# A change to a kernel

A Trainium2 kernel in Tile. Each change is traced through the code before it is run; then its result is given, and at the end why.

## The inputs

From the reference program:

~~~python
D_MODEL = 1024
BATCH = 1
SEQ = 256
DEPTH = 2
GRID_W = 64
CTX_LEN = 256
MIX_WIDTH = D_MODEL
FNET_WIDTH = MIX_WIDTH // 2
FNET_GROUPS = 4
FNET_GROUP_DIM = FNET_WIDTH // FNET_GROUPS
GLA_WIDTH = MIX_WIDTH - FNET_WIDTH
GLA_HEADS = 4
GLA_DV = GLA_WIDTH // GLA_HEADS
GLA_DK = GLA_DV // 2
GLA_QK = GLA_HEADS * GLA_DK
GATE_RANK = 16
GATE_NORMALIZER = 16.0
GLA_CHUNK = 64
D_FF = 2816
N_EXPERTS = 8
TOP_K = 2
EXPERT_FF = 3584
N_DENSE = (DEPTH + 1) // 2
N_MOE = DEPTH // 2
EPS = 1e-6
SPLIT_POINTS = (FNET_WIDTH,
                FNET_WIDTH + GLA_QK,
                FNET_WIDTH + 2 * GLA_QK,
                FNET_WIDTH + 2 * GLA_QK + GLA_WIDTH,
                FNET_WIDTH + 2 * GLA_QK + 2 * GLA_WIDTH,
                FNET_WIDTH + 2 * GLA_QK + 2 * GLA_WIDTH + GATE_RANK)
IN_WIDTH = FNET_WIDTH + 2 * GLA_QK + 2 * GLA_WIDTH + 2 * GATE_RANK
kernel_name = 'hybrid_fnet_gla_moe_dit'
_drawn_inputs = setup_inputs
def setup_inputs(seed: int = 0) -> dict:
    key = jax.random.key(seed)
    ks = jax.random.split(key, 26)
    nrm = lambda k, shape, s: jax.random.normal(k, shape, jnp.float32) * s
    D = D_MODEL
    return {
        'x': nrm(ks[0], (BATCH, SEQ, D), 1.0),
        'c': nrm(ks[1], (BATCH, D), 1.0),
        'ctx': nrm(ks[2], (BATCH, CTX_LEN, D), 1.0),
        'c_ctx': nrm(ks[3], (D,), 1.0),
        'w_mod': nrm(ks[4], (DEPTH, D, 6 * D), 0.5 * D ** -0.5),
        'b_mod': nrm(ks[5], (DEPTH, 6 * D), 0.02),
        'norm_mix_w': 1.0 + nrm(ks[6], (DEPTH, D), 0.02),
        'norm_ffn_w': 1.0 + nrm(ks[7], (DEPTH, D), 0.02),
        'w_in': nrm(ks[8], (DEPTH, D, IN_WIDTH), D ** -0.5),
        'w_gate_f': nrm(ks[9], (DEPTH, GATE_RANK, GLA_QK), GATE_RANK ** -0.5),
        'b_gate_f': nrm(ks[10], (DEPTH, GLA_QK), 0.5),
        'w_gate_b': nrm(ks[11], (DEPTH, GATE_RANK, GLA_QK), GATE_RANK ** -0.5),
        'b_gate_b': nrm(ks[12], (DEPTH, GLA_QK), 0.5),
        'gla_norm_w': 1.0 + nrm(ks[13], (DEPTH, GLA_DV), 0.02),
        'w_out': nrm(ks[14], (DEPTH, MIX_WIDTH, D), MIX_WIDTH ** -0.5),
        'ffn_w1': nrm(ks[15], (N_DENSE, D, D_FF), D ** -0.5),
        'ffn_w3': nrm(ks[16], (N_DENSE, D, D_FF), D ** -0.5),
        'ffn_w2': nrm(ks[17], (N_DENSE, D_FF, D), D_FF ** -0.5),
        'router_w': nrm(ks[18], (N_MOE, D, N_EXPERTS), D ** -0.5),
        'moe_w1': nrm(ks[19], (N_MOE, N_EXPERTS, D, EXPERT_FF), D ** -0.5),
        'moe_w3': nrm(ks[20], (N_MOE, N_EXPERTS, D, EXPERT_FF), D ** -0.5),
        'moe_w2': nrm(ks[21], (N_MOE, N_EXPERTS, EXPERT_FF, D), EXPERT_FF ** -0.5),
        'final_norm_w': 1.0 + nrm(ks[22], (D,), 0.02),
    }
def setup_inputs(seed=0):
    import zlib
    import numpy as np
    out = dict(_drawn_inputs(seed))
    spreads = {}
    factors = {'norm_mix_w': 4.62, 'norm_ffn_w': 3.311, 'gla_norm_w': 8.0, 'final_norm_w': 2.83}
    for name, (base, spread) in spreads.items():
        noise = np.random.default_rng([zlib.crc32(name.encode()), seed]).standard_normal(out[name].shape)
        drawn = base * np.exp(spread * noise) if base else spread * noise
        out[name] = __import__('jax').numpy.asarray(drawn.astype(out[name].dtype))
    for name, factor in factors.items():
        out[name] = (out[name] * factor).astype(out[name].dtype)
    return out
~~~

## The kernel

This version passes the check below. Parts that the changes do not touch are left out, as marked.

~~~python
import math
from contextlib import ExitStack
import numpy as np
import concourse.bass as bass
import concourse.tile as tile
from concourse import mybir
from concourse._compat import with_exitstack
F32 = mybir.dt.float32
F32R = mybir.dt.float32r
BF = mybir.dt.bfloat16
I32 = mybir.dt.int32
U32 = mybir.dt.uint32
AF = mybir.ActivationFunctionType
OP = mybir.AluOpType
PSUM = bass.MemoryType.PSUM
D = 1024
L = 256
KB = 8
DFF = 2816
NFB = DFF // 128
NE = 8
EFF = 3584
EPS = 1e-6
LEVELS = [1, 2, 4, 8, 16, 32, 64]
NRM, NHM, NLM, AHI, ALO = 12, 3, 2, 2, 1
LATER = 250
MA = 2
NHB = 4
TURNS = (128, 64, 128, 64, 128, 64, 128, 64)
# ... lines 30 to 35 stand in the diff
    ident = np.eye(128)
    tri1 = i[:, None] <= i[None, :]
    sq = np.stack([ident, np.ones((128, 128)), tri1], 1)
    masks = []
    for h in LEVELS:
        m = ((i[:, None] // (2 * h)) == (i[None, :] // (2 * h))) & ((i[:, None] // h) != (i[None, :] // h))
        masks.append(m)
    masks = np.stack(masks, 1).astype(np.int32)
    l = np.arange(L)
    ang = 2 * np.pi * ((l[:, None] * l[None, :]) % L) / L
    dl = np.concatenate([np.cos(ang), np.sin(ang)], 1).reshape(2, 128, 512).transpose(1, 0, 2)
    ang = 2 * np.pi * ((i[:, None] * i[None, :]) % 128) / 128
    s = 1.0 / math.sqrt(L * 128)
    dd = np.stack([np.cos(ang) * s, -np.sin(ang) * s], 1)
    f = np.float32
    i8 = np.arange(8)
    rt = np.concatenate([(i8[None, :] < i8[:, None]).reshape(-1), np.arange(1, 129), RANKS, TURNS, i8, 1024 * (i8 == 0)])
    return {
# ... lines 54 to 60 left out
def hybrid_kernel(ctx: ExitStack, tc: tile.TileContext, a: dict, out: bass.AP, dbg=None, upto="end"):
# ... lines 62 to 66 left out
    consts = ctx.enter_context(tc.tile_pool(name="consts", bufs=1))
# ... lines 68 to 87 left out
    def place_of(x, n, keep=False):
        if x in places:
            make, again = places[x].pop(0)
            if again and not keep:
                places[x].append((make, again - 1))
# ... lines 93 to 111 left out
    def split_unit(u, place=None):
        raw, shape = u
        with tc.high_priority():
            hi, lo = place or (place_of("hi", raw.shape[1]), place_of("lo", raw.shape[1]))
            ins = nc.scalar.activation(hi, raw, AF.Copy).ins
            behind(ins, W.pop("after", None))
            if place is None:
                W["last"] = ins
            nc.vector.tensor_tensor(lo, raw, hi.bitcast(F32), op=OP.subtract)
        return [x.rearrange("p (a b) -> p a b", a=shape[0]) for x in (hi, lo)]
    def wsrc(w2d, r0, nb, c0, cols):
        return w2d[r0:r0 + nb * 128, c0:c0 + cols].rearrange("(k p) c -> p k c", p=128)
    def mm3(ps, lh, ll, rh, rl, start, stop):
        nc.tensor.matmul(ps, lh, rh, start=start, stop=False)
        nc.tensor.matmul(ps, lh, rl, start=False, stop=False)
        nc.tensor.matmul(ps, ll, rh, start=False, stop=stop)
    tables = {"now": None, "load": None, "users": []}
    def behind(ins, other):
        if other is not None:
            tc.add_manual_dep(ins, other.name, mybir.DependencyInfo(mybir.DependencyClass.NoSync,
                                                                    mybir.DependencyReason.DATA))
    class InOrder:
        def __init__(self, engine):
            self.engine, self.last = engine, None
        def __getattr__(self, name):
            def call(*args, **kw):
                r = getattr(self.engine, name)(*args, **kw)
                behind(r.ins, self.last)
                self.last = r.ins
                return r
            return call
    dv, av = InOrder(nc.vector), InOrder(nc.scalar)
    def table_for(func):
        want = "silu_and_others" if func == AF.Silu else "natural_log_exp_and_others"
        if tables["load"] is None or tables["now"] != want:
# ... lines 147 to 150 left out
    def table_act(dst, src, func, **kw):
# ... lines 152 to 154 left out
        tables["users"].append(ins)
    def table_av(dst, src, func):
        table_for(func)
        ins = av.activation(dst, src, func).ins
        behind(ins, tables["load"])
        tables["users"].append(ins)
    cols = consts.tile([128, 56], F32, name="cols")
    nc.scalar.dma_start(cols, a["k_cols"])
# ... lines 163 to 168 left out
    ident, ones, tri1 = (sqc[:, j, :] for j in range(3))
# ... lines 170 to 178 left out
    pcol = cols[:, 16:50]
    cs = consts.tile([128, 16], F32, name="cs")
    cst = mx0.tile([128, KB, 32], F32, name="cst", tag="ch0")
# ... lines 182 to 192 left out
    for s in range(2):
        xs = mx0.tile([128, 2, D], F32, name="xs", tag=("ul", "gs")[s])
        for t in range(2):
            xin.append(xs[:, t, :])
    def rstd_of(ss, pool, first=None):
        y = pool.tile([128, 1], F32, name="rsy", tag="rsy", bufs=4)
        v = pool.tile([128, 1], F32, name="rsv", tag="rsv", bufs=4)
        bias = epsc if first is None else first
        table_act(y, ss, AF.Ln, scale=1.0 / D, bias=bias)
        nc.vector.scalar_tensor_tensor(v, ss, 1.0 / D, bias, op0=OP.mult, op1=OP.add)
        table_act(y, y, AF.Exp, scale=-0.5)
        nc.vector.scalar_tensor_tensor(v, y, v, y, op0=OP.mult, op1=OP.mult)
        nc.vector.tensor_scalar(v, v, -0.5, 1.5, op0=OP.mult, op1=OP.add)
        nc.vector.tensor_mul(y, y, v)
        return y
    def rstd_newton(ss, first, pool, i):
        v, w, y, t = (pool.tile([128, 1], F32, name=f"rn{j}", tag=f"rn{j}{i}") for j in range(4))
        nc.vector.scalar_tensor_tensor(v, ss, 1.0 / D, first, op0=OP.mult, op1=OP.add)
        nc.vector.tensor_scalar(t.bitcast(I32), v.bitcast(I32), 1, None, op0=OP.logical_shift_right)
        nc.vector.tensor_scalar(w, v, -0.5, None, op0=OP.mult)
        nc.vector.tensor_scalar(y.bitcast(I32), t.bitcast(I32), -1.0, float(0x5F3759DF), op0=OP.mult, op1=OP.add)
        yield
        for _ in range(3):
            nc.vector.scalar_tensor_tensor(t, y, w, y, op0=OP.mult, op1=OP.mult)
            yield
            nc.vector.scalar_tensor_tensor(y, t, 1.5, y, op0=OP.add, op1=OP.mult)
            yield
        yield y
    def norm_tile(xt, pool, bufs=2, junk=None):
        ss = cA.tile([128, 1], F32, name="ss", tag="ss", bufs=4)
        xn = xt if junk is not None else pool.tile([128, D], F32, name="xn", tag="xn", bufs=bufs)
        nc.scalar.activation(xn if junk is None else junk, xt, AF.Square, accum_out=ss)
        y = rstd_of(ss, cA)
        nc.vector.tensor_scalar(xn, xt, y, None, op0=OP.mult)
        return xn
    def h_steps(xns, blks, acol, bcol, pool, tr, h32tag, off=0, mix=(0, 1)):
        for k2 in range(4):
            ps = tr([128, 512]).rearrange("p (j t) -> p j t", j=2)
            for j in range(2):
                kb = 2 * k2 + j
                for t in range(2):
                    nc.tensor.transpose(ps[:, j, t * 128:(t + 1) * 128],
                                        xns[t][:, kb * 128:(kb + 1) * 128], ident)
            for j in range(2):
                kb = 2 * k2 + j
# ... lines 238 to 240 left out
                ak, bk = acol[:, kb:kb + 1], bcol[:, kb:kb + 1]
                h32 = pool.tile([128, 256], F32, name="h32", **h32tag)
                if mix[kb % len(mix)]:
                    W["act"] = nc.scalar.activation(hi, ps[:, j, :], AF.Identity, scale=ak, bias=bk).ins
                    nc.vector.tensor_scalar(h32, ps[:, j, :], ak, bk, op0=OP.mult, op1=OP.add)
                else:
                    nc.scalar.activation(h32, ps[:, j, :], AF.Identity, scale=ak, bias=bk)
                    nc.scalar.activation(hi, h32, AF.Copy)
                W["dve"] = nc.vector.tensor_tensor(lo, h32, hi.bitcast(F32), op=OP.subtract).ins
            yield
    with tc.high_priority():
        table_act(cs, cols[:, 0:16], AF.Silu)
        nc.vector.tensor_copy(cst[:, :, 0:2], cs.rearrange("p (x k) -> p k x", x=2))
    nc.vector.tensor_copy(sel, ident.rearrange("p (c q) -> p c q", c=4)[:, :, 0:2])
# ... lines 255 to 264 left out
    for kb in range(KB):
# ... lines 266 to 276 left out
        if 0 < kb < 7:
            nc.tensor.matmul(idle, ident, raw[:, 0:512], start=True, stop=True)
    with tc.high_priority():
        nc.scalar.activation(rows[:, 0:256], mps[:, 0:256], AF.Copy)
# ... lines 281 to 287 left out
    def acols(l, which, mc, x):
        o = (0 if which == 0 else 16) + l * 8
        ac = modp.tile([128, 8], F32, name=f"ac{l}{which}{x}")
        nc.vector.scalar_tensor_tensor(ac, mc[:, x, 8:16], 1.0, pcol[:, o:o + 8], op0=OP.add, op1=OP.mult)
# ... lines 292 to 294 left out
    hb = [blk() for _ in range(KB)]
# ... lines 296 to 301 left out
    def x_steps():
# ... lines 303 to 308 left out
        yield from h_first[1]
    if "h" in dbg:
        for kb in range(KB):
# ... lines 312 to 321 left out
    def mod_chunk(l, col, n_src, rows_out=None, cols_out=None):
        accs = []
        for x in range(n_src):
# ... lines 325 to 327 left out
            accs.append(acc)
        for q in range(4):
            raw, _ = load_unit(wsrc(a["w_mod"][l], q * 256, 2, col, 512), (2, 512), ring="mraw")
            rv = raw.rearrange("p (a b) -> p a b", a=2)
            for k in range(2):
                kb = q * 2 + k
                for x in range(n_src):
                    with later(LATER):
                        nc.vector.scalar_tensor_tensor(accs[x], rv[:, k, :], cs[:, x * 8 + kb:x * 8 + kb + 1],
                                                       accs[x], op0=OP.mult, op1=OP.add)
# ... lines 338 to 373 left out
    def gate_weights(l, his, los):
        turn["mraw"] = 2
        raw = load_unit(wsrc(a["w_in"][l], 0, 8, L0, 32), (8, 32), ring="mraw")[0].rearrange("p (k d c) -> p k d c", k=8, d=2)
        for i in range(2):
# ... lines 378 to 380 left out
            flat = gin[i].rearrange("p k g c -> p (k g c)")
# ... lines 382 to 385 left out
    def mixer(l, hb, mx, mxe, psp, cat, wl, h_next, mods):
        first = l == 0
# ... lines 388 to 390 left out
        ns = len(seqs)
# ... lines 392 to 405 left out
        def feat(c0, ncol, s0, sink):
            n = 512 - s0 * 256
            nb = ncol // 128
# ... lines 409 to 474 left out
        def pick(s, rows, i, o, n, h, step):
            base = ch[s][rows, i, o:o + 1]
# ... lines 477 to 485 left out
        def gla():
# ... lines 487 to 490 left out
            for i in range(4):
# ... lines 492 to 498 left out
                for s in range(2):
                    table_act(eb[s][:, dr, c * 256:(c + 1) * 256], t1[:, s * 256:(s + 1) * 256], AF.Exp,
                              scale=1.0 / 16)
# ... lines 502 to 672 left out
        for c0 in range(2):
# ... lines 674 to 690 left out
    def w_out(l, cat, seqs, psp, resid, gx, tmp, coff, half, step=None, last=None):
# ... lines 692 to 699 left out
        def add(ps, s, t, hh):
# ... lines 701 to 735 left out
        if kb not in cats:
# ... lines 737 to 757 left out
        for kb in range(8):
# ... lines 759 to 764 left out
    rxp = tc.alloc_tile_pool(name="rx", bufs=1, side="right", reuse_waits="tile")
# ... lines 766 to 768 left out
        some = [hbp.tile([128, 2, 512], F32R, name="hbk") for _ in range(4)]
# ... lines 770 to 773 left out
    rcp = tc.alloc_tile_pool(name="rc", bufs=1, side="right", reuse_waits="tile")
    ff = tc.alloc_tile_pool(name="ff", bufs=1, side="right", reuse_waits="tile")
    resid = {}
    for t in range(4):
        resid[t] = (rcp if t < 2 else rxp).tile([128, D], F32, name=f"resid{t}")
        src = a["ctx"] if t < 2 else a["x"]
        nc.scalar.dma_start(resid[t], src[0, (t % 2) * 128:(t % 2 + 1) * 128, :])
    class Norms:
# ... lines 782 to 785 left out
        def half(self, t, hh):
# ... lines 787 to 803 left out
        def step(self):
# ... lines 805 to 817 left out
        for kb in range(8):
# ... lines 819 to 838 left out
    before = rt[:, 0:64].rearrange("p (e f) -> p e f", e=8)
    iota = rt[:, 64:192]
# ... lines 841 to 850 left out
    CTX, X, ALL = slice(0, 256), slice(256, 512), slice(0, 512)
# ... lines 852 to 855 left out
    def up(p, w, ts):
        for kb in range(KB):
            mm3(p[:, ts], w[0][:, kb, :], w[1][:, kb, :], h2[kb][:, 0, ts], h2[kb][:, 1, ts], kb == 0, kb == KB - 1)
    def gated(p1, p3):
        sil = ff.tile([128, 512], F32, name="sil", tag="sil", bufs=2)
        table_act(sil, p1, AF.Silu)
        nc.vector.tensor_mul(sil, sil, p3)
        hb_ = blk()
        nc.scalar.activation(hb_[:, 0, :], sil, AF.Copy)
        nc.vector.tensor_tensor(hb_[:, 1, :], sil, hb_[:, 0, :].bitcast(F32), op=OP.subtract)
        return hb_
    groups = [(0, 8), (8, 8), (16, 6)]
    for gi, (f0, nf) in enumerate(groups):
        hT = []
        first = []
        if gi == 0:
            first = [(up_weights(f, n), up_bank()) for f, n in ((0, "ffn_w1"), (0, "ffn_w3"), (1, "ffn_w1"))]
            for w, p in first:
                up(p, w, CTX)
            while n2.step():
                pass
        for f in range(f0, f0 + nf):
            pp = []
            for n in ("ffn_w1", "ffn_w3"):
                if first:
                    w, p = first.pop(0)
# ... lines 882 to 885 left out
                pp.append(p)
            hT.append(gated(*pp))
            pull(m1, 2)
        last = gi == 2
        if last:
# ... lines 891 to 896 left out
            AXM = acols(1, 1, modc[1, 1], 0)
            nc.vector.tensor_mul(rwa, rw, AXM[0][:, :, None].to_broadcast([128, KB, NE]))
            nc.vector.tensor_mul(rw, rw, AXM[1][:, :, None].to_broadcast([128, KB, NE]))
            nc.vector.tensor_reduce(lgb, rw.rearrange("p k e -> p e k"), axis=mybir.AxisListType.X, op=OP.add)
            lgbp = small(None)[:, :NE]
            nc.tensor.matmul(lgbp, ones, lgb, start=True, stop=True)
            nc.vector.tensor_copy(lgb, lgbp)
        for tiles in (((0, 1), (2, 3)) if last else ((0, 1, 2, 3),)):
            for hh in range(2):
                cc = slice(hh * 512, (hh + 1) * 512)
                pss = {t: psF.tile([128, 512], F32, name="y", tag="y", bufs=4) for t in tiles}
                for j0 in range(0, nf, 2):
                    if n1:
                        n1.step()
                    hi, lo = split_unit(load_unit(wsrc(a["ffn_w2"][0], (f0 + j0) * 128, 2, hh * 512, 512), (2, 512)))
                    for t in tiles:
                        ts = slice(t * 128, (t + 1) * 128)
                        for j in range(2):
                            mm3(pss[t], hT[j0 + j][:, 0, ts], hT[j0 + j][:, 1, ts], hi[:, j, :], lo[:, j, :],
                                j0 + j == 0, j0 + j == nf - 1)
                        if j0 + 2 == nf:
                            tm = ff.tile([128, 512], F32, name="tm", tag="tm", bufs=2)
                            nc.vector.tensor_mul(tm, pss[t], gp[0, 2][0 if t >= 2 else 1][:, cc])
                            nc.vector.tensor_add(resid[t][:, cc], resid[t][:, cc], tm)
                            if last:
                                n1.half(t, hh)
# ... lines 923 to 925 left out
    if "r1" in dbg:
        for t in range(4):
            nc.sync.dma_start(dbg["r1"][:, t], resid[t])
    assert not n1.step()
# ... lines 930 to 932 left out
    if upto == "ffn0":
        hbp.release()
        rxp.release()
# ... lines 936 to 938 left out
    mx1 = tc.alloc_tile_pool(name="mx1", bufs=1, side="right", reuse_waits="tile")
    ps1 = tc.alloc_tile_pool(name="ps1", bufs=1, space=PSUM, reuse_waits="tile")
# ... lines 941 to 943 left out
    def cat1(kb):
        if kb not in cats1:
            pair = hbp.tile([128, 2, 2, 256], F32R, name="hbk")
            k0 = kb - kb % 2
            cats1.update({k0: pair[:, 0], k0 + 1: pair[:, 1]})
# ... lines 949 to 952 left out
    mixer(1, h1, mx1, mxe, ps1, cat1, wl1, n1.gens.pop(), iter(()))
    def mx1e():
        return mxe.tile([128, 512], F32, name="e", tag="e", bufs=4)
    nM = Norms(1, 1, modc[1, 1], None, lambda: mx1.tile([128, 512], F32, name="sq", tag="km", bufs=2))
    lgp, routing, VEC = {}, [], [nc.vector]
    def logits(t, hh):
        if hh == 0:
            lgp[t] = small(None)[:, :NE]
        ps = small(None)
        for j in range(4):
            c0 = hh * 512 + j * 128
            nc.tensor.transpose(ps[:, j * 128:(j + 1) * 128], resid[t][:, c0:c0 + 128], ident)
        xT = mx1e()
        nc.scalar.activation(xT, ps, AF.Copy)
# ... lines 967 to 970 left out
        if hh:
            VEC[0].scalar_tensor_tensor(lg[:, t - 2, :], lgp[t], nM.ys[t], lgb, op0=OP.mult, op1=OP.add)
# ... lines 973 to 976 left out
    oh0 = rxp.tile([128, 2, 128], F32, name="oh", tag="oh0")
    g0 = []
    def one_hot(oh, e, t):
        return VEC[0].tensor_scalar(oh[:, t], iota, pm[:, t, e:e + 1], nM.ys[2 + t],
                                op0=OP.is_equal, op1=OP.mult)
    def route(t):
# ... lines 983 to 986 left out
        dv.tensor_tensor(c1, lf_, le, op=OP.is_gt)
        dv.tensor_tensor(c2, lf_, le, op=OP.is_equal)
        dv.tensor_mul(c2, c2, before)
        dv.tensor_add(c1, c1, c2)
        dv.tensor_reduce(rank[:, t], c1, axis=mybir.AxisListType.X, op=OP.add)
# ... lines 992 to 998 left out
    def gather_first(t):
        if t == 0:
            g0.extend(ps1.tile([128, 512], F32, name="g0", tag="mm", bufs=4) for _ in range(2))
        for kb in range(KB):
            nc.tensor.matmul(g0[kb // 4][:, (kb % 4) * 128:(kb % 4 + 1) * 128],
                             resid[2 + t][:, kb * 128:(kb + 1) * 128], oh0[:, t],
                             start=(t == 0 and kb % 4 == 0), stop=(t == 1 and kb % 4 == 3))
    def router_half(t, hh):
        nM.half(t, hh)
        routing.append(logits(t, hh))
# ... lines 1009 to 1016 left out
    def moe_up(wn, i, c0, cols, k0, nk):
        return load_unit(wsrc(expert(wn, i), k0 * 128, nk, c0, cols), (nk, cols))
# ... lines 1019 to 1023 left out
    held = dict(places)
    places.clear()
    def split_ahead(qd):
        i, part = qd // 2, slice(qd % 2 * 1024, (qd % 2 + 1) * 1024)
        W["after"] = W["last"]
# ... lines 1029 to 1034 left out
    w_out(1, cat1, (1,), ps1, resid, [gp[1, 1][0]], mx1e, 256, router_half, router_step,
# ... lines 1036 to 1050 left out
    dv.tensor_reduce(mxl, lg, axis=mybir.AxisListType.X, op=OP.max)
    dv.tensor_tensor(comb, lg, mxl[:, :, None].to_broadcast([128, 2, 8]), op=OP.subtract)
# ... lines 1053 to 1061 left out
    if "r2" in dbg:
        for t in range(2):
            nc.sync.dma_start(dbg["r2"][:, t], resid[t + 2])
    if upto == "mix1":
        ps1.release()
        rxp.release()
        return
    mo = tc.alloc_tile_pool(name="moe", bufs=1, side="right", reuse_waits="tile")
    mb = tc.alloc_tile_pool(name="moeb", bufs=1, side="right", reuse_waits="tile")
    wm = ctx.enter_context(tc.tile_pool(name="weightsM", bufs=1, reuse_waits="tile"))
    def tokens(e):
        hg = mb.tile([128, 2, KB, 128], F32R, name="hg", tag=f"hg{e % 2}")
        return hg[:, 0], hg[:, 1]
    heads = [(lambda t=t: mb.tile([128, 2048], F32, name="head", tag=t), n) for t, n in (("macc", MA), ("hg1", 0))]
    HG = {0: tokens(0)}
    more = [(lambda x=x: wm.tile([128, 2048], F32, name="raw", tag=x), math.inf) for x in (f"raw{i}" for i in range(6, NRM))]
# ... lines 1078 to 1082 left out
    for x, n in (("hi", NHM - 2), ("lo", NLM - 2)):
# ... lines 1084 to 1087 left out
    hgh, hgl = HG[0]
    h32 = [mb.tile([128, 4, 128], F32, name="h32", tag="ys", bufs=2) for _ in range(2)]
    for turn_ in range(2):
        for eng in range(2):
            for j in range(4):
                k4 = turn_ ^ eng
                kb = 4 * k4 + j
                ak, bk, pj = AXM[0][:, kb:kb + 1], AXM[1][:, kb:kb + 1], g0[k4][:, j * 128:(j + 1) * 128]
                if eng:
                    dv.tensor_scalar(h32[k4][:, j, :], pj, ak, bk, op0=OP.mult, op1=OP.add)
                else:
                    W["after"] = av.activation(hgh[:, kb, :], pj, AF.Identity, scale=ak, bias=bk).ins
    for k4 in range(2):
        ks = slice(4 * k4, 4 * k4 + 4)
        dv.tensor_tensor(hgl[:, ks, :], h32[k4], hgh[:, ks, :].bitcast(F32), op=OP.subtract)
    dv.tensor_mul(comb, comb, selm)
    dv.tensor_reduce(den, comb, axis=mybir.AxisListType.X, op=OP.add)
# ... lines 1105 to 1107 left out
    psM = ctx.enter_context(tc.tile_pool(name="psM", bufs=1, space=PSUM, reuse_waits="tile"))
# ... lines 1109 to 1111 left out
    def scps():
        return psM.tile([128, 512], F32, name="sc", tag="sc", bufs=6 - NHB)
    acc = []
    turns = modp.tile([128, 6, 8], F32, name="turns")
    def plan():
        nc.tensor.matmul(cntp, ones, selm, start=True, stop=True)
        yield
        sc = [mo.tile([128, 6, 8, 8], F32, name="plan", tag="sil", bufs=2) for _ in range(2)]
        by, c1, c2 = sc[0], sc[1][:, 0], sc[1][:, 1]
        key, rk = sc[1][:, 2, 0], sc[1][:, 2, 1]
# ... lines 1122 to 1127 left out
        dv.tensor_add(key, src[:, 5], ahead0)
        yield
        ke, kf = key[:, :, None].to_broadcast([128, 8, 8]), key[:, None, :].to_broadcast([128, 8, 8])
        dv.tensor_tensor(c1, kf, ke, op=OP.is_gt)
        dv.tensor_tensor(c2, kf, ke, op=OP.is_equal)
        dv.tensor_mul(c2, c2, before)
        dv.tensor_add(c1, c1, c2)
        dv.tensor_reduce(rk, c1, axis=mybir.AxisListType.X, op=OP.add)
        yield
        dv.tensor_tensor(c1, rk[:, None, :].to_broadcast([128, 8, 8]), ranks[:, :, None].to_broadcast([128, 8, 8]),
                         op=OP.is_equal)
        for r in range(6):
            dv.tensor_mul(by[:, r], c1, src[:, r, None, :].to_broadcast([128, 8, 8]))
        dv.tensor_reduce(turns, by, axis=mybir.AxisListType.X, op=OP.add)
        yield
        dv.tensor_copy(whole[:, 0:8], turns[:, 4])
        dv.tensor_tensor(key, turns[:, 5], rooms, op=OP.subtract)
        dv.tensor_reduce(rk[:, 0:1], key, axis=mybir.AxisListType.X, op=OP.max)
        dv.tensor_reduce(rk[:, 1:2], src[:, 5], axis=mybir.AxisListType.X, op=OP.max)
        dv.tensor_scalar(rk[:, 0:1], rk[:, 0:1], 0.0, None, op0=OP.max)
        dv.tensor_copy(whole[:, 8:10], rk[:, 0:2])
    gates = []
    fws = []
    def expert_pass(base, rooms_of, number, PM, CB):
# ... lines 1152 to 1157 stand in the diff
            oh, n = OH[e], rooms_of[e]
            for t in range(2):
                for o in range(0, 128, n):
                    dv.tensor_scalar(oh[:, t, o:o + n], iota[:, 0:n], PM(t, e), nM.ys[2 + t],
                                     op0=OP.is_equal, op1=OP.mult)
            yield
            if short(e):
                HG[e] = hg = mb.tile([128, KB, 64], F32, name="hgs", tag=f"hg{e % 2}")
                ps = scps()
                for k4 in range(2):
                    for kb in range(4 * k4, 4 * k4 + 4):
                        for t in range(2):
                            nc.tensor.matmul(ps[:, kb * 64:(kb + 1) * 64], resid[2 + t][:, kb * 128:(kb + 1) * 128],
                                             oh[:, t, 0:64], start=(t == 0), stop=(t == 1))
                    yield
                for kb in range(KB):
                    av.activation(hg[:, kb, :], ps[:, kb * 64:(kb + 1) * 64], AF.Identity,
                                  scale=AXM[0][:, kb:kb + 1], bias=AXM[1][:, kb:kb + 1])
                return
            HG[e] = tokens(e)
            for k4 in range(2):
                ps = scps()
                for j in range(4):
                    kb = 4 * k4 + j
                    for t in range(2):
                        nc.tensor.matmul(ps[:, j * 128:(j + 1) * 128], resid[2 + t][:, kb * 128:(kb + 1) * 128],
                                         oh[:, t, :], start=(t == 0), stop=(t == 1))
                yield
                h32 = mb.tile([128, 4, 128], F32, name="h32", tag="ys", bufs=2)
                hgh, hgl = (x[:, 4 * k4:4 * k4 + 4, :] for x in HG[e])
                for j in range(4):
                    kb = 4 * k4 + j
                    av.activation(h32[:, j, :], ps[:, j * 128:(j + 1) * 128], AF.Identity,
                                  scale=AXM[0][:, kb:kb + 1], bias=AXM[1][:, kb:kb + 1])
                av.activation(hgh, h32, AF.Copy)
                yield
                dv.tensor_tensor(hgl, h32, hgh.bitcast(F32), op=OP.subtract)
        def add_rows(e, hh, t, ps):
            if not acc:
                acc.append(mb.tile([128, 2, D], F32, name="macc", tag="macc"))
            to = acc[0][:, t, hh * 512:(hh + 1) * 512]
            if e == 0 and base == 0:
                dv.tensor_scalar(to, ps, CB(t, e), None, op0=OP.mult)
            else:
                dv.scalar_tensor_tensor(to, ps, CB(t, e), to, op0=OP.mult, op1=OP.add)
            if e == NE - 1:
                squared(t, hh)
        def finish(e, y):
            oh = OH[e]
            gated = base > 0 or e == NE - 1
            ps = scps()
            for t in range(2):
                nc.tensor.transpose(ps[:, t * 128:(t + 1) * 128], oh[:, t, :], ident)
            def high(hh):
                yh, yl = (mb.tile([128, 512], F32R, name=n, tag="ys", bufs=2) for n in ("yh", "yl"))
                av.activation(yh, y[hh], AF.Copy)
                return yh, yl
            if not gated and not short(e):
                yh, yl = high(0)
                yield
            oht = mo.tile([128, 256], F32 if gated or short(e) else F32R, name="oht", tag="oht")
            dv.tensor_scalar(oht, ps[:, 0:256], 0.0, None, op0=OP.is_gt)
            o = [oht[:, t * 128:(t + 1) * 128] for t in range(2)]
            if short(e):
                ys = mb.tile([128, 512], F32, name="yg", tag="ys", bufs=2)
                for hh in range(2):
                    r = slice(hh * 64, hh * 64 + 64)
                    if gated:
                        dv.tensor_mul(ys[r], y[0][r], gates[0][r, hh * 512:(hh + 1) * 512])
                    elif hh == 0:
                        av.activation(ys, y[0], AF.Copy)
                yield
                for t in range(2):
                    ps = [scps() for _ in range(2)]
                    for hh in range(2):
                        r = slice(hh * 64, hh * 64 + 64)
                        nc.tensor.matmul(ps[hh], o[t][r], ys[r], start=True, stop=True)
# ... lines 1235 to 1239 left out
            if gated:
                yield
                for hh in range(2):
                    yh = mb.tile([128, 512], F32, name="yg", tag="ys", bufs=2)
                    dv.tensor_mul(yh, y[hh], gates[0][:, hh * 512:(hh + 1) * 512])
                    yield
                    ps = [scps() for _ in range(2)]
# ... lines 1247 to 1252 left out
            for hh in range(2):
                dv.tensor_tensor(yl, y[hh], yh.bitcast(F32), op=OP.subtract)
# ... lines 1255 to 1261 left out
                ps = [scps() for _ in range(2)]
# ... lines 1263 to 1271 left out
        def gate_rows():
            if gates:
                return
            gates.append(place_of("raw", D, keep=True))
            for hh in range(2):
                dg = mb.tile([128, 4, 128], F32, name="dg", tag="ys", bufs=2)
                for j in range(4):
                    k = 4 * hh + j
                    dv.tensor_scalar(dg[:, j, :], ident, gcol[:, k:k + 1], None, op0=OP.mult)
                yield
                ps = scps()
                nc.tensor.matmul(ps, ones, dg.rearrange("p a b -> p (a b)"), start=True, stop=True)
                yield
                av.activation(gates[0][:, hh * 512:(hh + 1) * 512], ps, AF.Copy)
                yield
        def residual():
            for t in range(2):
                for cc in (slice(0, 512), slice(512, 1024)):
                    dv.tensor_mul(acc[0][:, t, cc], acc[0][:, t, cc], gates[0][:, cc])
                    yield
                    dv.tensor_add(acc[0][:, t, cc], acc[0][:, t, cc], resid[2 + t][:, cc])
                    yield
# ... lines 1294 to 1325 stand in the diff
            for b in range(cols // 512):
                ps = scps()
                for f in range(4):
                    i = 4 * b + f
                    o = i // step * (cols // 2) + i % step
                    nc.tensor.transpose(ps[:, f * 128:(f + 1) * 128], flat[:, o:o + 127 * step + 1:step], ident)
                yield
                ps4 = ps.rearrange("p (f s) -> p f s", f=4)
                hi, lo = (ht[:, x, 4 * b:4 * b + 4] for x in range(2))
                av.activation(hi, ps4, AF.Copy)
# ... lines 1336 to 1352 stand in the diff
                    bc = slice(b * 512, (b + 1) * 512)
                    for j in range(nk):
                        kb = k0 + j
                        nc.tensor.matmul(H[i][b], hgh[:, kb, :], hi[:, j, bc], start=(kb == 0), stop=False)
                        nc.tensor.matmul(H[i][b], hgh[:, kb, :], lo[:, j, bc], start=False, stop=False)
                    for j in range(nk):
                        kb = k0 + j
                        nc.tensor.matmul(H[i][b], hgl[:, kb, :], hi[:, j, bc], start=False, stop=(kb == 7))
# ... lines 1361 to 1369 stand in the diff
                ht = HT[e, c]
                for j in range(nj):
                    on, off = first and j == 0, last and j == nj - 1
                    for hh in range(2):
                        xc = slice(hh * 512, (hh + 1) * 512)
                        if short(e):
                            nc.tensor.matmul(Y[e][0][hh * 64:hh * 64 + 64], ht[:, j0 + j, half], hi[:, j, xc],
                                             start=on, stop=off)
                        else:
                            f = half * step + j0 + j
                            mm3(Y[e][hh], ht[:, 0, f, :], ht[:, 1, f, :], hi[:, j, xc], lo[:, j, xc], on, off)
                return then
            def load():
                r0 = c0 + half * (cols // 2)
                rows = expert("moe_w2", number(e))[r0:r0 + cols // 2].rearrange("(p s) d -> p s d", s=step)
# ... lines 1385 to 1412 stand in the diff
            for _ in gather(0):
                pass
        todo, his, ahead, todo_done = steps(), [], [], []
        def fill():
            while len(his) + len(ahead) < AHI:
                load, products, whole_ = next(todo, (None, None, None))
                if load is None:
                    if not todo_done:
                        todo_done.append(1)
                        fws.append(place_of("raw", D))
                        src = bass.AP(tensor=a["final_norm_w"].tensor, offset=a["final_norm_w"].offset,
                                      ap=[[0, 128], [1, D]])
                        behind(nc.sync.dma_start(fws[-1], src).ins, W["load"])
                    break
                u = units.pop(0) if units else load()
                if isinstance(u, tuple):
                    raw, shape = u
                    hi = None
                    if not whole_:
                        hi = place_of("hi", raw.shape[1])
                        with tc.high_priority():
                            behind(av.activation(hi, raw, AF.Copy).ins, W.pop("after", None))
                    u = raw, shape, hi
                his.append((u, products))
            while his and len(ahead) < ALO:
                u, products = his.pop(0)
                if isinstance(u, tuple):
                    raw, shape, hi = u
                    parts = [raw, raw]
                    if hi is not None:
                        lo = place_of("lo", raw.shape[1])
                        with tc.high_priority():
                            dv.tensor_tensor(lo, raw, hi.bitcast(F32), op=OP.subtract)
                        parts = [hi, lo]
                    u = [x.rearrange("p (a b) -> p a b", a=shape[0]) for x in parts]
                ahead.append((u, products))
        fill()
        while ahead:
# ... lines 1451 to 1453 left out
            while behind_work and not pull(behind_work[0], 1):
                behind_work.pop(0)
# ... lines 1456 to 1461 left out
    def squared(t, hh):
        cc, ss = slice(hh * 512, (hh + 1) * 512), ssf[:, t, hh:hh + 1]
        if hh == 0:
            res[t] = mb.tile([128, 2, D], F32, name="res", tag=f"hg{t}")[:, 0]
        r = res[t]
        nc.scalar.activation(r[:, 512:], acc[0][:, t, cc], AF.Square, accum_out=ss)
        if hh == 0:
            nc.vector.tensor_scalar(ss, ss, 1.0 / D, EPS, op0=OP.mult, op1=OP.add)
            nc.gpsimd.tensor_mul(r[:, cc], acc[0][:, t, cc], fws[-1][:, cc])
    def output():
        gens = [rstd_newton(ssf[:, t, 1:2], ssf[:, t, 0:1], modp, t) for t in range(2)]
        yf = list(zip(*gens))[-1]
        for hh in range(2):
            cc = slice(hh * 512, (hh + 1) * 512)
            for t in range(2):
                if hh:
                    nc.vector.scalar_tensor_tensor(res[t][:, cc], acc[0][:, t, cc], yf[t], fws[-1][:, cc],
                                                   op0=OP.mult, op1=OP.mult)
                else:
                    nc.scalar.activation(res[t][:, cc], res[t][:, cc], AF.Copy, scale=yf[t])
# ... lines 1482 to 1484 left out
    def number(e):
        if e not in kept:
            kept[e] = nc.values_load(whole[0:1, e:e + 1], engines=[SP], min_val=0, max_val=NE - 1,
                                     skip_runtime_bounds_check_because="a sum of 0 to 7, each once, times a one-hot row")
        return kept[e]
    def by_turn(t, e):
# ... lines 1491 to 1493 left out
    expert_pass(0, TURNS, number, by_turn,
                lambda t, e: comb[:, t, 0:1] if e == 0 else turns[:, 2 + t, e:e + 1])
    output()
    if upto != "nofb":
        for column, room, base in ((8, 0, 0), (9, 128, 128)):
            over = nc.values_load(whole[0:1, column:column + 1], min_val=0, max_val=256)
            with tc.If(over > room):
                tables.update(load=None, users=[])
                expert_pass(base, (128,) * NE, lambda e: e, by_number, lambda t, e: comb[:, t, e:e + 1])
                output()
            tables.update(load=None, users=[])
    mb.release()
    mo.release()
    hbq.release()
    rxp.release()
_INS = ["x", "ctx", "w_mod", "b_mod", "w_in", "w_out", "ffn_w1", "ffn_w3", "ffn_w2", "router_w", "moe_w1",
        "moe_w3", "moe_w2", "final_norm_w"]
def kernel(**inputs):
    import concourse.bacc as bacc
    from concourse.bass_utils import run_bass_kernel_spmd
# ... lines 1514 to 1516 left out
    cols = np.concatenate([np.reshape(inputs[n], (-1, 128)) for n in
                           ("c", "c_ctx", "norm_mix_w", "norm_ffn_w", "gla_norm_w")] + [np.zeros((6, 128), np.float32)])
    cols[50, 16::32] = 1
    arrays["k_cols"] = np.ascontiguousarray(cols.T)
    gw = np.zeros((4, 32, 2, 128), np.float32)
    for g in range(4):
        d, half = "fb"[g // 2], slice(g % 2 * 128, g % 2 * 128 + 128)
        gw[g, :16] = np.swapaxes(inputs["w_gate_" + d][:, :, half], 0, 1)
        gw[g, 16] = inputs["b_gate_" + d][:, half]
# ... lines 1526 to 1533 left out
~~~

## The check

Each version is built for the chip and then run in the instruction-level simulator with its race detector on. The run must end, and the outputs must be finite and agree with the reference within bounds. A version can fail by a data race, a semaphore race, a deadlock, NaN or inf, wrong values, a read of memory that it has not written, or a refusal by the build. The simulator fills memory that was never written with NaN and refuses most reads of bytes that still belong to an earlier tile. Tile gives a tile its slot at its first write; tiles of one tag take their slots in the order in which the code first writes them, while other ready work may be reordered; a deadlock over slots is found when the kernel is built.

## Change 1, to the kernel above

~~~diff
--- before.py
+++ after.py
@@ -30,6 +30,8 @@
 LONG, SHORT = iter((0, 1, 2, 3)), iter((4, 5, 6, 7))
 RANKS = [next(LONG) if n == 128 else next(SHORT) for n in TURNS]
 CHUNKS = [(0, 1024), (1024, 1024), (2048, 1024), (3072, 512)]
+WIDE = [(0, 2048), (2048, 1536)]
+WIDE_END = [(0, 2048), (2048, 1024), (3072, 512)]
 U0, Q0, K0, V0, G0, L0 = 0, 512, 768, 1024, 1536, 2048
 def host_consts():
     i = np.arange(128)
@@ -1152,6 +1154,8 @@
         OH = {0: oh0}
         behind_work = []
         short = lambda e: rooms_of[e] == 64
+        def chunks_of(e):
+            return CHUNKS if not short(e) else WIDE_END if e == NE - 1 else WIDE
         def gather(e):
             if e or PM is not by_turn:
                 OH[e] = (mo if e % 2 else rxp).tile([128, 2, 128], F32, name="oh", tag=f"oh{e % 2}")
@@ -1294,32 +1298,38 @@
         H, Y, HT, chunks = {}, {}, {}, []
         if base or PM is not by_turn:
             dv.last = av.last = None
+        def part_of(e, c, b):
+            return min(512, chunks_of(e)[c][1] // (2 if short(e) else 1) - 512 * b)
         def gate(e, c):
             HT[e, c] = sil = mo.tile([128, 2, 512], F32, name="sil", tag="sil", bufs=2)
-            n = min(512, CHUNKS[c][1] // (2 if short(e) else 1))
             for b, h in enumerate(H[0]):
+                n = part_of(e, c, b)
                 table_av(sil[:, b, :n], h[:, :n], AF.Silu)
         def chunk(e, c):
-            sil, cols = HT[e, c], CHUNKS[c][1]
+            sil, cols = HT[e, c], chunks_of(e)[c][1]
             step = cols // 256
-            n = min(512, cols // (2 if short(e) else 1))
             for b, h in enumerate(H[1]):
+                n = part_of(e, c, b)
                 dv.tensor_mul(sil[:, b, :n], sil[:, b, :n], h[:, :n])
-            if c == 2:
-                behind_work.append(gather(e + 1) if e + 1 < NE else residual() if base == 0 else iter(()))
+            if c == len(chunks_of(e)) - 2 and e + 1 < NE:
+                behind_work.append(gather(e + 1))
             if e == NE - 1 and c == 1 and base == 0:
-                behind_work.append(gate_rows())
+                behind_work.extend([gate_rows(), residual()])
             if e == 0 and c == 0 and PM is by_turn:
                 behind_work.append(plan())
             yield
             flat = sil.rearrange("p b c -> p (b c)")
             if short(e):
-                ps = scps()
-                for j in range(step):
-                    nc.tensor.transpose(ps[:, j * 128:(j + 1) * 128], flat[:, j:cols // 2:step], ident)
-                yield
-                ht = mo.tile([128, 4, 2, 64], F32, name="hts", tag="ht", bufs=2)
-                av.activation(ht[:, :step].rearrange("p j h s -> p (j h s)"), ps[:, :step * 128], AF.Copy)
+                ht = mo.tile([128, 8, 2, 64], F32, name="hts", tag="ht", bufs=2)
+                for j0 in range(0, step, 4):
+                    if j0:
+                        yield
+                    ps = scps()
+                    n = min(4, step - j0)
+                    for j in range(n):
+                        nc.tensor.transpose(ps[:, j * 128:(j + 1) * 128], flat[:, j0 + j:cols // 2:step], ident)
+                    yield
+                    av.activation(ht[:, j0:j0 + n].rearrange("p j h s -> p (j h s)"), ps[:, :n * 128], AF.Copy)
                 HT[e, c] = ht
                 return
             ht = mo.tile([128, 2, 8, 128], F32R, name="ht", tag="ht", bufs=2)
@@ -1336,17 +1346,19 @@
                 dv.tensor_tensor(lo, ps4, hi.bitcast(F32), op=OP.subtract)
             HT[e, c] = ht
         def up(e, c, i, k0, nk, then):
-            c0, cols = CHUNKS[c]
+            c0, cols = chunks_of(e)[c]
             def products(hi, lo):
-                nb = 1 if short(e) else cols // 512
+                nb = -(-cols // (1024 if short(e) else 512))
                 if k0 == 0:
                     H[i] = [psM.tile([128, 512], F32, name="h", tag="h", bufs=NHB) for _ in range(nb)]
                 if short(e):
-                    n = cols // 2
                     for j in range(nk):
-                        for x in range(2):
-                            nc.tensor.matmul(H[i][0][x * 64:x * 64 + 64, :n], HG[e][:, k0 + j, :],
-                                             hi[:, j, x * n:(x + 1) * n], start=(k0 + j == 0), stop=(k0 + j == 7))
+                        for b in range(nb):
+                            n = part_of(e, c, b)
+                            for x in range(2):
+                                o = x * cols // 2 + 512 * b
+                                nc.tensor.matmul(H[i][b][x * 64:x * 64 + 64, :n], HG[e][:, k0 + j, :], hi[:, j, o:o + n],
+                                                 start=(k0 + j == 0), stop=(k0 + j == 7))
                     return then
                 hgh, hgl = HG[e]
                 for b in range(nb):
@@ -1361,9 +1373,9 @@
                 return then
             return (lambda: moe_up(("moe_w1", "moe_w3")[i], number(e), c0, cols, k0, nk)), products, short(e)
         def down(e, c, half, j0, nj, then):
-            c0, cols = CHUNKS[c]
+            c0, cols = chunks_of(e)[c]
             step = cols // 256
-            first, last = c == 0 and half == 0 and j0 == 0, c == len(CHUNKS) - 1 and half == 1 and j0 + nj == step
+            first, last = c == 0 and half == 0 and j0 == 0, c == len(chunks_of(e)) - 1 and half == 1 and j0 + nj == step
             def products(hi, lo):
                 if first:
                     Y[e] = [psM.tile([128, 512], F32, name="y", tag="y", bufs=2) for _ in range(1 if short(e) else 2)]
@@ -1385,28 +1397,28 @@
                 return load_unit(rows[:, j0:j0 + nj], (nj, D))
             return load, products, short(e)
         def downs(e, c, nj, then):
-            step = CHUNKS[c][1] // 256
+            step = chunks_of(e)[c][1] // 256
             for half in range(2):
                 for j0 in range(0, step, nj):
                     yield down(e, c, half, j0, nj, then if half and j0 + nj == step else None)
         def steps():
-            end = len(CHUNKS) - 1
+            end = [len(chunks_of(e)) - 1 for e in range(NE)]
             for e in range(NE):
-                for c, (c0, cols) in enumerate(CHUNKS):
-                    small_ = e == NE - 1 and c == end
+                for c, (c0, cols) in enumerate(chunks_of(e)):
+                    small_ = e == NE - 1 and c == end[e]
                     nk = (1024 if small_ else 2048) // cols
                     for i in range(2):
                         for k0 in range(0, KB, nk):
                             then = (lambda e=e, c=c: chunks.append(chunk(e, c))) if i else lambda e=e, c=c: gate(e, c)
                             yield up(e, c, i, k0, nk, then if k0 + nk == KB else None)
                     if e or c:
-                        prev = (e, c - 1) if c else (e - 1, end)
+                        prev = (e, c - 1) if c else (e - 1, end[e - 1])
                         yield from downs(*prev, 1 if small_ else 2, None if c else
                                          lambda p=e - 1: behind_work.append(finish(p, Y[p])))
             def finished():
                 for _ in finish(NE - 1, Y[NE - 1]):
                     pass
-            yield from downs(NE - 1, end, 1, finished)
+            yield from downs(NE - 1, end[NE - 1], 1, finished)
         if base:
             dv.tensor_scalar(pm, pm, -float(base), None, op0=OP.add)
         if PM is not by_turn:
~~~

### Trace

1. Diff in order:
- `WIDE`, `WIDE_END`: chunk lists for the 64-row experts. TURNS makes these experts 1, 3, 5 and 7; expert 7 takes `WIDE_END`.
- `chunks_of(e)`: picks the list.
- `part_of`, `gate`, `chunk`: widths per bank; tags "sil" (mo, 2 bufs), "h" (4 banks).
- `gather(e + 1)` is appended at `c == len(chunks_of(e)) - 2`; `residual()` moves behind `gate_rows()`.
- Short transposes: groups of 4, tag "sc" (2 banks), "ht" as [128, 8, 2, 64].
- `up`: `nb` banks for short experts, indices `o`. `down`, `downs`, `steps`: `end` per expert.

2. Widths. Short, 2048: `part_of` gives min(512, 1024) = 512 and then 512. 1536: 512, then 768 − 512 = 256. 1024: 512. 512: 256. Long: 1024 gives 512 and 512; 512 gives 512. `nb` is 2, 2, 1, 1 for short and 2, 1 for long. `sil` has two rows of 512, so b reaches 1 at most. Every write fits.

3. Banks. Does a wide expert need more "h" banks? H[0] and H[1] have two each, four in all, which equals NHB = 4 and is what a long 1024 chunk uses. With 6 − NHB = 2 for "sc" and 2 for "y", the sum is 8 banks. No growth.

4. Matmuls in `up`. For 2048, nk = 1, k0 runs 0 to 7; o = 0 and 512 for x = 0, 1024 and 1536 for x = 1. For 1536: o = 0 (n 512), 512 (n 256), 768, 1280 (ends at 1536). Outputs at partitions 0-63 and 64-127 occupy different quadrants, so one `start` does not clear the other half's bits; the Trainium skill's PSUM page puts the zero region at bank × written quadrants. Each bank gets one start per half, at k0 + j = 0. Correct.

5. Transposes. 2048: step 8, `flat[:, j:1024:8]` is 128 columns, j0 = 0 and 4. 1536: step 6, `flat[:, j:768:6]` is 128 columns, groups of 4 and 2. `ht` is 8·2·64 = 1024 floats, 4 KiB, while the long "ht" is [128, 2, 8, 128], 8 KiB: the slot does not grow. `down` reads `ht[:, j0 + j, half]` with j0 + j < step, all written. Rows in `load` are 1024 = 128·8 and 768 = 128·6. Sound.

6. A 1536-column unit through `load_unit` is a new size below the 2048 slot. The body of `load_unit` is left out; no judgement from it.

7. The moved gather. Question: does `gather(e + 1)` still come after `finish(e - 1)`? Both use one "oh" slot: `(mo if e % 2 else rxp).tile(..., tag=f"oh{e % 2}")`, so OH[2] takes the slot of OH[0] = `oh0`, also `rxp` tag "oh0", with a pool of `bufs=1`. `finish(0, ...)` reads OH[0] in `nc.tensor.transpose(ps[...], oh[:, t, :], ident)`.

8. Before the change: gather(e + 1) was appended in chunk 2, after both chunk 0's and chunk 1's units had gone by; `finish(e - 1)` had been appended after the downs that follow chunk 0's ups. The order was finish, then gather.

9. After it, e = 1, hand-run of `steps()`:
- c = 0: up(1, 0, 0, k0 = 0..7), `gate(1, 0)`; up(1, 0, 1, k0 = 0..7), whose last `then` appends `chunk(1, 0)` to `chunks`.
- Next, `downs(0, 3, 2, ...)`: the chunk of 512 columns, step 2, so just two units (half 0 and half 1). The second one's `then` appends `finish(0, Y[0])`.
- `chunk(1, 0)`, on its first pull, multiplies and then tests c == 2 − 2 = 0 and 2 < NE: it appends `gather(2)` to `behind_work` at once.

10. The pull of `chunks` is in lines left out. One pull per unit puts the first pull of `chunk(1, 0)` at or before the first of the two down units, so `gather(2)` is in the list before `finish(0)`. Only a first pull delayed past both units would reverse that, and nothing printed asks for such a delay. The list is served from its head (`pull(behind_work[0], 1)`), so the whole of gather(2) is written ahead of finish(0).

11. Does that merely cost time, or can it not be satisfied? The first write of OH[2] is `dv.tensor_scalar(oh[:, t, o:o + n], ...)`. It needs the slot of OH[0], which is released only after all its accessors, including finish(0)'s transposes. Expert 2 is long, so gather(2) then takes two `scps()` tiles, written by matmuls that read `oh[:, t, :]` of OH[2]. finish(0)'s `ps = scps()` is a later tile of tag "sc" with 2 bufs, so it is first written after those two and needs the first of them freed.

12. So: the finish(0) transposes wait for gather(2)'s first "sc" tile; that tile waits for matmuls on OH[2]; OH[2] waits for the slot of OH[0]; OH[0] waits for the finish(0) transposes. A cycle. Could reordering of ready work break it? First writes within a tag keep code order, so finish's "sc" tile cannot overtake. `dv` also chains its instructions, so finish(0)'s `oht` cannot precede gather(2)'s one-hot either.

13. Experts 3 and 5 repeat the pattern: gather(4) against OH[2], gather(6) against OH[4]. Expert 7 has no gather, since e + 1 < NE is false. HG[2] takes tag hg0, whose readers were expert 0's ups, already written; no second cycle there.

14. Remaining place: `gate_rows()` then `residual()` are appended at chunk(7, 1), in that order, so `gates[0]` exists before residual reads it; `acc[0]` exists from finish(0) on. That hunk holds.

15. Weighing: arithmetic, banks and layouts are consistent. The fault is the early append of gather for two-chunk experts. It does not depend on run-time timing, only on the unseen pull rate of `chunks`. The expected failure is a slot deadlock, met when the kernel is built, at OH[2] against OH[0].

Verdict before the run: it deadlocks (chance of passing: 14 in 100).

### Result

The version deadlocked.

~~~text
DeadlockException: Deadlock detected!
Tile oh_7617 (needed by I-7618, InstTensorScalarPtr from kernel.py::140) is waiting for a slot of tag 'oh0' of pool 'rx' (bufs=1); all of that tag's slots are held by oh_6271.
Tile y_7815 (needed by I-7816, InstMatmult from kernel.py::1388) is waiting for a slot of tag 'y' (without tag= or offset=, a tile's tag is its name) of pool 'psM' (bufs=2); all of that tag's slots are held by y_6976, y_6977.
Tile raw_7934 (needed by I-7935, InstDMACopy from kernel.py::104) is waiting for a slot of tag 'raw8' of pool 'weightsM' (bufs=1); all of that tag's slots are held by raw_7805.
If the tiles on a line above must be live at the same time, raise bufs= for their tag or give some of them another tag.
  line 1542, in kernel: with tile.TileContext(nc) as tc:
~~~

## Trying a fix

Steps 9 to 12 found it: `oh_7617` is gather(2)'s OH[2], and `oh_6271` is `oh0`, still owed to finish(0). `y_7815` behind `y_6976` and `y_6977` likely awaits the same finish; `raw_7934` is likely backlog. Wide experts need gather queued behind finish.

~~~diff
--- before.py
+++ after.py
@@ -1312,5 +1312,5 @@
                 n = part_of(e, c, b)
                 dv.tensor_mul(sil[:, b, :n], sil[:, b, :n], h[:, :n])
-            if c == len(chunks_of(e)) - 2 and e + 1 < NE:
+            if c == 2 and e + 1 < NE:
                 behind_work.append(gather(e + 1))
             if e == NE - 1 and c == 1 and base == 0:
@@ -1415,5 +1415,6 @@
                         prev = (e, c - 1) if c else (e - 1, end[e - 1])
                         yield from downs(*prev, 1 if small_ else 2, None if c else
-                                         lambda p=e - 1: behind_work.append(finish(p, Y[p])))
+                                         lambda p=e - 1: behind_work.extend([finish(p, Y[p])] + (
+                                             [gather(p + 2)] if short(p + 1) and p + 2 < NE else [])))
             def finished():
                 for _ in finish(NE - 1, Y[NE - 1]):
~~~

Experts 1, 3 and 5 now queue finish(e - 1) and gather(e + 1) together, in that order; long experts keep chunk 2. Before up(e + 1, 0) come 16 up units and 8 down units, likely enough pulls for both generators, so HG[e + 1] should exist. The left-out pull rate, and new interleavings of the longer short chunk over the two "sc" banks, remain the risks; a pass is more likely than not. Chance of passing: 77 in 100.

The patched version passed the check.

The run confirms that the patched order builds and computes rightly in the simulator; the patched version was not run on a chip. It cures the fault by queue order and gives up only the early start of `gather(e + 1)` at the first chunk of experts 1, 3 and 5. That enough pulls occur is a guess at left-out lines, which the pass bears out without giving the rate. The hunk for expert 7's `residual()` was not tested alone.

## Why change 1 failed

The deciding rule is Tile's: first writes of one tag keep code order, and with one slot the next tile waits for every use of the last. The build's message reports the blocked tag. Before the change, the trigger `if c == 2:` came late enough in an expert of four chunks for `finish(e - 1)` to stand ahead of `gather(e + 1)` in `behind_work`, which is served from its head. The `sc` link of the cycle is inferred; the message does not list it.

On a chip. The build stops while the instructions are being ordered, so no program exists and nothing reaches a chip.

The trace in hindsight. The deciding steps 7 to 12 hold. Step 10 rested on the left-out pull of `chunks`; the stop on `oh0` bears out that `gather(2)` came first. Step 12's `sc` link is not in the message, which lists `y` and `raw8` waits that the trace did not name.

Step 6 made no judgement on the left-out `load_unit`; the patched version still loads the 1536-column units and passes. It also keeps the widths, banks and transposes of steps 2 to 5. Step 13's repeats at experts 3 and 5 were not run alone; the patched version orders both as it orders expert 1.

To carry over. When a change reduces the number of chunks and ties a prefetch to an index counted from the end, list which queued work now precedes which, and check every `bufs=1` tag whose old tile is still to be read by work now queued later.
